# A change to a kernel

A Trainium2 kernel in Tile. Each change is traced through the code before it is run; then its result is given, and at the end why.

## The inputs

From the reference program:

~~~python
D_MODEL = 1024
BATCH = 1
SEQ = 512
DEPTH = 2
GRID_W = 64
CTX_LEN = 256
NA_HEADS = 8
HEAD_DIM = 64
NA_WIDTH = NA_HEADS * HEAD_DIM
WIN_H = 8
WIN_W = 16
SG_GROUPS = 4
SG_CHUNK = 128
SG_WIDTH = 512
D_FF = 2816
ROPE_THETA = 10000.0
EPS = 1e-6
N_MOD = 9
Q0, K0, V0 = 0, NA_WIDTH, 2 * NA_WIDTH
U0 = 3 * NA_WIDTH
VS0 = U0 + SG_WIDTH
G0 = VS0 + SG_WIDTH
IN_COLS = G0 + 2 * D_MODEL
kernel_name = "hybrid_na_gmlp_macaron_dit"
_drawn_inputs = setup_inputs
def setup_inputs(seed: int = 0) -> dict:
    key = jax.random.key(seed)
    ks = jax.random.split(key, 24)
    f32 = jnp.float32
    nrm = lambda k, shape, s: jax.random.normal(k, shape, f32) * s
    D, L = D_MODEL, DEPTH
    return {
        "x": nrm(ks[0], (BATCH, SEQ, D), 1.0),
        "c": nrm(ks[1], (BATCH, D), 1.0),
        "ctx": nrm(ks[2], (BATCH, CTX_LEN, D), 1.0),
        "c_ctx": nrm(ks[3], (D,), 1.0),
        "w_ada": nrm(ks[4], (L, D, N_MOD * D), 0.5 * D ** -0.5),
        "b_ada": nrm(ks[5], (L, N_MOD * D), 0.02),
        "norm_g": 1.0 + nrm(ks[6], (L, 3, D), 0.02),
        "w_ff1_up": nrm(ks[7], (L, D, 2 * D_FF), D ** -0.5),
        "w_ff1_down": nrm(ks[8], (L, D_FF, D), D_FF ** -0.5),
        "w_in": nrm(ks[9], (L, D, IN_COLS), D ** -0.5),
        "b_gate": nrm(ks[10], (L, 2 * D), 0.02),
        "rpb": nrm(ks[11], (L, NA_HEADS, 2 * WIN_H - 1, 2 * WIN_W - 1), 0.1),
        "ln_v_g": 1.0 + nrm(ks[12], (L, SG_WIDTH), 0.02),
        "ln_v_b": nrm(ks[13], (L, SG_WIDTH), 0.02),
        "w_s": nrm(ks[14], (L, SG_GROUPS, SG_CHUNK, SG_CHUNK), 0.5 * SG_CHUNK ** -0.5),
        "b_s": 1.0 + nrm(ks[15], (L, SG_GROUPS, SG_CHUNK), 0.02),
        "w_pa": nrm(ks[16], (L, NA_WIDTH, D), NA_WIDTH ** -0.5),
        "w_pb": nrm(ks[17], (L, SG_WIDTH, D), SG_WIDTH ** -0.5),
        "w_o": nrm(ks[18], (L, D, D), D ** -0.5),
        "w_ff2_up": nrm(ks[19], (L, D, 2 * D_FF), D ** -0.5),
        "w_ff2_down": nrm(ks[20], (L, D_FF, D), D_FF ** -0.5),
        "final_g": 1.0 + nrm(ks[21], (D,), 0.02),
    }
def setup_inputs(seed=0):
    import zlib
    import numpy as np
    out = dict(_drawn_inputs(seed))
    spreads = {}
    factors = {'ctx': 2.846,
     'norm_g': 7.295,
     'b_gate': 8.0,
     'rpb': 34.573,
     'ln_v_g': 31.945,
     'ln_v_b': 29.703,
     'b_s': 8.0,
     'final_g': 7.608}
    for name, (base, spread) in spreads.items():
        noise = np.random.default_rng([zlib.crc32(name.encode()), seed]).standard_normal(out[name].shape)
        drawn = base * np.exp(spread * noise) if base else spread * noise
        out[name] = __import__('jax').numpy.asarray(drawn.astype(out[name].dtype))
    for name, factor in factors.items():
        out[name] = (out[name] * factor).astype(out[name].dtype)
    return out
~~~

## The kernel

This version passes the check below. Parts that the changes do not touch are left out, as marked.

~~~python
import numpy as np
import concourse.bacc as bacc
import concourse.bass as bass
import concourse.tile as tile
from concourse import mybir
from concourse.bass_utils import run_bass_kernel_spmd
F32 = mybir.dt.float32
F32R = mybir.dt.float32r
AF = mybir.ActivationFunctionType
ALU = mybir.AluOpType
P = 128
D = 1024
KD = D // P
DEPTH = 2
NX = 512
NC = 256
T = NX + NC
# ... lines 18 to 20 left out
HD = 64
WIN_W = 16
F = 2816
NF = F // P
EPS = 1e-6
N_MOD = 9
MAINS = ((0, 4), (4, 4), (8, 4), (12, 4), (16, 4))
LAST = (20, 2)
# ... lines 29 to 35 stand in the diff
ROT = 8
EVERY = (2, 3)
LAG_T = 2
LEAD = 3
# ... lines 40 to 53 stand in the diff
HALVES = ((0, 256), (256, 256))
EVEN = ((0, H), (H, H))
LAT = (0, NX)
BOTH = (CTX, LAT)
C_ADA = 0
C_NORM = DEPTH * N_MOD * KD
C_GATE = C_NORM + DEPTH * 3 * KD
# ... lines 61 to 74 left out
def rope_tables():
    lat, _, _ = token_order()
# ... lines 77 to 109 left out
def layout(inp):
# ... lines 111 to 117 left out
    d["condb"] = np.broadcast_to(cond.T.reshape(2, 1, D), (2, P, D))
# ... lines 119 to 128 left out
    for l in range(DEPTH):
        for n in ("1", "2"):
            u = cols_units(a[f"w_ff{n}_up"][l])
            up.append(np.stack([u[:NF], u[NF:]], 1).reshape(2 * NF, P, D))
# ... lines 133 to 153 left out
    d["bt"] = np.concatenate([bias_layout(a["rpb"][l]) for l in range(DEPTH)], 0)
# ... lines 155 to 158 left out
    d["rope"] = rope_tables().reshape(P, 1024)
# ... lines 160 to 164 left out
class Unit:
    __slots__ = ("src", "n", "split", "raw", "hi", "lo")
    def __init__(self, src, n, split=True):
        self.src, self.n, self.split = src, n, split
        self.raw = self.hi = self.lo = None
    def loads(self):
# ... lines 171 to 187 stand in the diff
        self.at = {id(u): i for i, u in enumerate(units)}
        self.first_load, self.last_step = {}, {}
        for i, (u, _) in enumerate(self.load_of):
            self.first_load.setdefault(id(u), i)
        for i, (u, name) in enumerate(self.step_of):
            self.last_step[id(u), name] = i
        self.loaded = self.done = self.used = 0
        self.raw_live = self.w_live = 0
    def tile(self):
        return self.pool.tile([P, 1024], F32R, tag="wq", bufs=self.n_w, name="wq")
    def split(self, src, hi, lo, eng):
        self.nc.scalar.copy(out=hi, in_=src)
# ... lines 200 to 211 stand in the diff
        }[name]()
# ... lines 213 to 224 stand in the diff
            u.raw[0] = None
            self.raw_live -= 1
# ... lines 227 to 244 stand in the diff
        self.done += 1
        return True
    def next_load(self):
        if self.loaded == len(self.load_of) or self.raw_live >= self.room:
            return False
        u, i = self.load_of[self.loaded]
        raw = self.pool.tile([P, 1024], F32, tag="wraw", bufs=self.n_raw, name="wraw")
        if isinstance(u, Pair):
            self.nc.sync.dma_start(out=raw, in_=u.src[i])
            u.raw.append(raw)
        else:
            self.nc.sync.dma_start(out=raw[:, :u.n], in_=u.src[:, :u.n])
            u.raw = raw
        self.raw_live += 1
        self.loaded += 1
        return True
    def advance(self, most=1):
        while True:
            moved = most > 0 and self.next_step()
            most -= moved
            if not (self.next_load() or moved):
                return
    def until(self, u, name):
        at = self.last_step[id(u), name]
        self.advance(max(0, at + 1 - self.done))
        assert self.done > at, "weights not resident"
    def take(self, units):
        for u in units:
            assert u is self.units[self.used], "weights out of order"
            self.used += 1
            if isinstance(u, Unit):
                if u.split:
                    self.until(u, None)
                else:
                    self.advance(0)
                    assert u.raw is not None, "weights not resident"
    def drop(self, units):
# ... lines 282 to 288 stand in the diff
        self.advance(0)
    def drop_quarter(self, u, name):
        u.q[name] = None
        self.w_live -= 1
class Core:
    def __init__(self, nc, tc, pools, A):
        self.nc, self.tc, self.A = nc, tc, A
        self.const, self.wts, self.big, self.tmp, self.psum, self.dram = pools
        self.region_of, self.pool = None, None
        self.tasks = []
        self.side = []
        self.side2 = []
        self.side3 = []
# ... lines 302 to 307 stand in the diff
    def ps(self, name="ps"):
        return self.psum.tile([P, 512], F32, tag="ps", bufs=8, name=name)
    def sm(self, n, name, bufs=4):
        return self.tmp.tile([P, n], F32, tag=name, bufs=bufs, name=name)
# ... lines 312 to 319 stand in the diff
                cm = self.tc.tile_pool(name=name, bufs=1, reuse_waits="tile")
                self.pool = (cm, cm.__enter__())
            self.region_of = name
        return self.pool and self.pool[1]
    def task(self, units, gen, own=False):
        self.tasks.append((units, gen, own))
# ... lines 326 to 331 stand in the diff
                    next(side[0])
                except StopIteration:
                    side.pop(0)
    def drain(self):
        while self.side or self.side2:
            self.step()
    def later(self, make):
        self.side2.append(make())
        return
# ... lines 341 to 347 stand in the diff
            else:
                self.stream.take(us)
            for n in gen() or ():
                for _ in range(1 if n is None else n):
                    self.step()
                self.stream.advance(0 if self.hold else 1)
            self.stream.drop(us)
        self.drain()
        self.region(None)
    def mm3(self, out, groups, w, xs, first, last):
# ... lines 358 to 360 left out
        for g, (o, n) in enumerate(groups):
            nc.tensor.matmul(out[g][:, :n], lhsT=wh, rhs=xh[:, o:o + n], start=first, stop=False)
            nc.tensor.matmul(out[g][:, :n], lhsT=wh, rhs=xl[:, o:o + n], start=False, stop=False)
        for g, (o, n) in enumerate(groups):
            nc.tensor.matmul(out[g][:, :n], lhsT=wl, rhs=xh[:, o:o + n], start=False, stop=last)
    def block(self, out, groups, unit, ks, xs, every=4):
        n = len(ks)
        for i in range(n):
            w = (unit.hi[:, ks[i]:ks[i] + P], unit.lo[:, ks[i]:ks[i] + P])
            self.mm3(out, groups, w, xs[i], i == 0, i == n - 1)
            if (i + 1) % every == 0 and i + 1 < n:
                yield
    def setup(self):
        nc, A, const = self.nc, self.A, self.const
        self.cond = const.tile([P, 16], F32, name="cond")
        nc.scalar.dma_start(out=self.cond, in_=A["cond"].rearrange("p k c -> p (k c)"))
        eye = const.tile([P, P + 2], F32, name="eye")
        nc.scalar.dma_start(out=eye, in_=A["eye"])
        self.eye, self.sel2 = eye[:, :P], eye[:, P:]
        self.cols = const.tile([P, C_ALL], F32, name="cols")
        nc.scalar.dma_start(out=self.cols, in_=A["cols"])
        self.ones = const.tile([P, P], F32, name="ones")
        nc.vector.memset(self.ones, 1.0)
        self.silu_c = const.tile([P, 16], F32, name="silu_c")
# ... lines 385 to 391 left out
        self.scale1 = const.tile([P, KD], F32, name="scale1")
        nc.vector.tensor_scalar(
            out=self.scale1, in0=self.cols[:, C_ADA + KD:C_ADA + 2 * KD], scalar1=1.0, scalar2=None, op0=ALU.add
# ... lines 395 to 400 left out
        self.mods = [const.tile([P, N_MOD, 2, KD], F32, name=f"mods{l}") for l in range(DEPTH)]
        self.xs = self.dram.tile([KD, P, T], F32, name="xs")
        self.half_gate = const.tile([P, DEPTH * 16], F32, name="half_gate")
    def setup_late(self):
        nc = self.nc
        nc.vector.tensor_scalar(
            out=self.half_gate, in0=self.cols[:, C_GATE:C_GATE + DEPTH * 16], scalar1=0.5, scalar2=None, op0=ALU.mult
        )
    def tables(self):
        nc = self.nc
        pool = self.region("A")
        self.bt = [pool.tile([P, 1024], F32, tag=f"bt{i}", name="bt") for i in range(2)]
        self.rope = pool.tile([P, 1024], F32, name="rope")
        nc.sync.dma_start(out=self.rope, in_=self.A["rope"])
# ... lines 415 to 423 stand in the diff
        for c in range(2):
            self.nc.scalar.activation(out=self.condb[c], in_=self.condb[c], func=AF.Silu)
    def ada_units(self, l, idx):
        nc = self.nc
        m = self.mods[l][:, idx]
        conds = (0,) if l == DEPTH - 1 and idx >= 5 else (0, 1)
        def part(d, unit):
            for c in conds:
                if c:
                    yield
                nc.vector.scalar_tensor_tensor(
                    out=self.products, in0=unit.raw, scalar=1.0, in1=self.condb[c], op0=ALU.mult, op1=ALU.mult,
                    accum_out=m[:, c, d:d + 1],
                )
            self.stream.drop([unit])
            if d == KD - 1:
# ... lines 440 to 446 stand in the diff
        def post():
            b = self.cols[:, C_ADA + (l * N_MOD + idx) * KD:][:, :KD]
            for c in conds:
                nc.vector.tensor_tensor(out=m[:, c], in0=m[:, c], in1=b, op=ALU.add)
            if idx % 3 == 1:
                g = self.cols[:, C_NORM + (l * 3 + idx // 3) * KD:][:, :KD]
                for c in conds:
                    nc.vector.scalar_tensor_tensor(
                        out=m[:, c], in0=m[:, c], scalar=1.0, in1=g, op0=ALU.add, op1=ALU.mult
                    )
            if idx % 3 == 2:
                for c in conds:
                    nc.vector.tensor_scalar(out=m[:, c], in0=m[:, c], scalar1=0.5, scalar2=None, op0=ALU.mult)
        units = [Unit(self.A["ada"][(l * N_MOD + idx - 2) * KD + d], 1024, split=False) for d in range(KD)]
        return [((l, idx), ([u], lambda d=d, u=u: start(d, u), True)) for d, u in enumerate(units)]
    def extras(self, n):
        self.owed += n
        while self.owed >= 1:
            self.owed -= 1
            if self.extra:
                self.task(*self.extra.pop(0)[1])
    def require(self, l, idx):
        while self.extra and self.extra[0][0] <= (l, idx):
            self.task(*self.extra.pop(0)[1])
        def rest():
            while self.side3 and (l, idx) not in self.made:
                self.step()
        self.task([], rest)
    def mod(self, l, idx, d, grp):
        assert (l, idx) in self.made, (l, idx)
        return self.mods[l][:, idx, int(grp[0] >= NX), d:d + 1]
    @staticmethod
    def parts(grp):
        o, n = grp
        cut = min(max(NX - o, 0), n)
        return [(a, m, a - o) for a, m in ((o, cut), (o + cut, n - cut)) if m]
    def square(self, box, d, grp, eng=None, merge=True):
# ... lines 484 to 488 left out
        else:
            eng.tensor_tensor(out=sq, in0=x, in1=x, op=ALU.mult)
# ... lines 491 to 493 left out
        else:
            self.nc.gpsimd.tensor_tensor(out=sums[-1], in0=sums[-1], in1=sq, op=ALU.add)
    def rowsum(self, box, grp):
        n = grp[1]
        ps = self.ps("ss")
        tiles = box.pop(("sq", grp))
        for i, sq in enumerate(tiles):
            j = i % 4
            self.nc.tensor.matmul(
                ps[32 * j:32 * j + 32, :n], lhsT=self.ones[:, :32], rhs=sq, start=i < 4, stop=i + 4 >= len(tiles),
# ... lines 504 to 506 left out
    def rstd(self, box, grp, waits=(1, 1, 1), keep=False):
# ... lines 508 to 510 left out
        for _ in range(waits[0]):
# ... lines 512 to 515 left out
        for _ in range(waits[1]):
# ... lines 517 to 529 left out
        for _ in range(waits[2]):
# ... lines 531 to 542 left out
    def norm(self, l, i, box, h, grp, waits=(1, 1, 1), keep=False):
# ... lines 544 to 550 left out
        for d in range(KD + lag):
            if d < KD:
                us[d] = self.t3("nu")[:, :n]
                for p in self.parts(grp):
                    a, m, at = p
                    nc.vector.scalar_tensor_tensor(
                        out=us[d][:, at:at + m], in0=self.x[d][:, a:a + m], scalar=self.mod(l, 3 * i + 1, d, p),
                        in1=r[:, at:at + m], op0=ALU.mult, op1=ALU.mult,
# ... lines 559 to 564 left out
            if d >= lag:
                e = d - lag
                for p in self.parts(grp):
                    a, m, at = p
                    nc.vector.scalar_tensor_tensor(
                        out=hl[e][:, a:a + m], in0=us[e][:, at:at + m], scalar=self.mod(l, 3 * i, e, p),
                        in1=hh[e][:, a:a + m].bitcast(F32), op0=ALU.add, op1=ALU.subtract,
# ... lines 572 to 576 left out
    def combine(self, h):
        nc = self.nc
        hh, hl = h
        pool = self.region("F")
        tile = lambda name: pool.tile([P, T], F32R, tag="tw", bufs=3 * KQ, name=name)
        sub = lambda out, x, y: nc.vector.tensor_tensor(out=out, in0=x, in1=y, op=ALU.subtract)
        t = self.t = {"t42": [], "t3": [], "t1": []}
        lo, hi = slice(0, H), slice(H, T)
        for k in range(KQ):
            b = []
            for d in (k, k + KQ):
                b.append(self.t3("hb"))
                nc.gpsimd.tensor_tensor(out=b[-1], in0=hh[d].bitcast(F32), in1=hl[d].bitcast(F32), op=ALU.add)
            yield
            u, v = b
            sub(u[:, lo], u[:, hi], u[:, lo])
            sub(u[:, hi], v[:, hi], u[:, hi])
            sub(v[:, hi], v[:, hi], u[:, lo])
            sub(v[:, lo], v[:, lo], v[:, hi])
# ... lines 596 to 599 left out
                t["t3"].append((tile("t3h"), tile("t3l")))
            c = slice((k % 2) * H, (k % 2) * H + H)
            self.parted(u[:, hi], *(x[:, c] for x in t["t3"][-1]))
            t["t1"].append(u)
            yield
    def parted(self, src, hi, lo):
        self.nc.scalar.copy(out=hi, in_=src)
        self.nc.vector.tensor_tensor(out=lo, in0=src, in1=hi.bitcast(F32), op=ALU.subtract)
    def settle(self, h):
        while self.side2:
            self.step()
        for k, u in enumerate(self.t["t1"]):
            self.parted(u[:, :H], h[0][k][:, H:], h[1][k][:, H:])
        self.t["t1"] = None
    def operand(self, h, name, k):
        if name == "t3":
            tiles, o = self.t["t3"][k // 2], (k % 2) * H
        elif name in ("t2", "t4"):
            tiles, o = self.t["t42"][k], H * (name == "t2")
        else:
            row, o = {"b11": (k, 0), "t1": (k, H), "b21": (k + KQ, 0), "b22": (k + KQ, H)}[name]
            tiles = h[0][row], h[1][row]
# ... lines 622 to 627 stand in the diff
            wh, wl = w[:, k * P:(k + 1) * P], w[:, 512 + k * P:512 + (k + 1) * P]
            xh, xl = self.operand(h, other, k)
            nc.tensor.matmul(ps[:, :H], lhsT=wh, rhs=xh, start=first and k == 0, stop=False, skip_group_check=True)
            nc.tensor.matmul(ps[:, :H], lhsT=wh, rhs=xl, start=False, stop=False, skip_group_check=True)
            nc.tensor.matmul(
                ps[:, :H], lhsT=wl, rhs=xh, start=False, stop=last and k == KQ - 1, skip_group_check=True
            )
        self.stream.drop_quarter(pair, name)
    def new_h(self):
        return [self.t3("hh", F32R) for _ in range(KD)], [self.t3("hl", F32R) for _ in range(KD)]
    def split(self, name, src, grps):
        nc = self.nc
        hi = self.t3(name + "h", F32R)
        lo = self.t3(name + "l", F32R)
        o, n = grps[0][0], sum(g[1] for g in grps)
        nc.scalar.copy(out=hi[:, o:o + n], in_=src[:, o:o + n])
        nc.vector.tensor_tensor(
            out=lo[:, o:o + n], in0=src[:, o:o + n], in1=hi[:, o:o + n].bitcast(F32), op=ALU.subtract
        )
        return hi, lo
    def residual(self, l, idx, d, grp, ps):
        for p in self.parts(grp):
            o, n, at = p
            self.nc.vector.scalar_tensor_tensor(
                out=self.x[d][:, o:o + n], in0=ps[:, at:at + n], scalar=self.mod(l, idx, d, p), in1=self.x[d][:, o:o + n],
                op0=ALU.mult, op1=ALU.add,
            )
    def close(self, l, idx, units, xs, groups, box, after):
        ks = len(xs)
        def gen():
            left = list(units)
            self.nc.scalar.activation(out=self.sm(16, "nw")[:, :1], in_=self.ones[:, :1], func=AF.Sqrt)
            for gi, grp in enumerate(groups):
                if gi:
                    after(gi - 1)
                for d in range(KD):
                    ps = self.ps()
                    for k in range(ks):
                        i, c = divmod(d * ks + k, KD)
                        u = units[i]
                        if gi == 0 and u in left:
                            left.remove(u)
                            self.stream.take([u])
                        w = (u.hi[:, c * P:(c + 1) * P], u.lo[:, c * P:(c + 1) * P])
                        self.mm3([ps], [grp], w, xs[k](), k == 0, k == ks - 1)
                        if gi == len(groups) - 1 and c == KD - 1:
                            self.stream.drop([u])
                    self.residual(l, idx, d, grp, ps)
                    self.square(box, d, grp)
                    if gi == len(groups) - 1 and d >= HOLD:
                        self.hold = True
                    yield 2
            after(len(groups) - 1)
        self.task(units, gen, own=True)
    def opening(self, blocks, groups, h, done):
        def gen():
            out = [{} for _ in blocks]
            left = list(blocks)
            for gi, grp in enumerate(groups):
                self.drain_to(1 - gi)
                for o in out:
                    o[grp] = o[groups[0]][:, grp[0]:] if gi and groups == HALVES else self.ps()
                pairs = [(bi, k) for bi in range(len(blocks)) for k in range(KD)]
                pairs.sort(key=(lambda p: p[1]) if gi else (lambda p: (p[0] > 1, p[1])))
                for i, (bi, k) in enumerate(pairs):
                    u = blocks[bi]
                    if u in left:
                        left.remove(u)
                        self.stream.take([u])
                    self.mm3([out[bi][grp]], [grp], (u.hi[:, k * P:(k + 1) * P], u.lo[:, k * P:(k + 1) * P]),
# ... lines 698 to 700 left out
            self.stream.drop(blocks)
            done([[o[g] for g in ((groups[0],) if groups == HALVES else sorted(groups))] for o in out])
        self.task(blocks, gen, own=True)
    def drain_to(self, n):
        while len(self.side) > n:
            self.step()
    def ffn(self, l, f, groups, hbox, hgroups, xgroups, box, after, start=False):
        A = self.A
# ... lines 709 to 715 stand in the diff
        def act(j, out, grps):
            nc = self.nc
            s = self.t3("s")
            for gi, (o, n) in enumerate(grps):
                nc.scalar.activation(out=s[:, o:o + n], in_=out[0][gi][:, :n], func=AF.Silu)
                nc.vector.tensor_tensor(out=s[:, o:o + n], in0=s[:, o:o + n], in1=out[1][gi][:, :n], op=ALU.mult)
            g[j] = self.split("g", s, groups)
        def up_pair(j):
            nc = self.nc
            pair = ups[j][0]
            def gen():
                h = hbox["h"]
                if j == j0:
                    self.settle(h)
                self.stream.take([pair])
                x, y, z = self.ps("px"), self.ps("py"), self.ps("pz")
                c, e, s = self.t3("ce"), self.t3("ce"), self.t3("s")
                left, right = slice(0, H), slice(H, T)
                add = lambda out, p, t: nc.vector.tensor_tensor(out=out, in0=p[:, :H], in1=t, op=ALU.add)
                silu = lambda t: nc.scalar.activation(out=t, in_=t, func=AF.Silu)
                copy = lambda out, p: nc.scalar.copy(out=out, in_=p[:, :H])
                self.seven(pair, "a11", "b11", x, True, False, h)
                copy(c[:, left], x)
# ... lines 739 to 748 stand in the diff
                yield
                self.seven(pair, "s3", "t3", x, False, False, h)
                add(e[:, right], x, e[:, left])
# ... lines 752 to 767 stand in the diff
            def gen(u):
                grps = hgroups if seven and not start else groups
                ps = [self.ps() for _ in grps]
                yield from self.block(ps, grps, u, [k * P for k in range(KD)], list(zip(*hbox["h"])), UP_EVERY)
                out.append(ps)
                if len(out) == 2:
                    act(j, out, grps)
# ... lines 775 to 781 stand in the diff
                outs[1].append(out[2])
            self.opening(ups[0] + ups[1][:1], hgroups, lambda: hbox["h"], done)
        def begin():
            nc = self.nc
            blocks = ups[0] + ups[1][:1]
            held = {}
            def load(d):
                held[d] = [self.t3("ch") for _ in range(3)]
# ... lines 790 to 792 left out
            def raw(d):
                ch = held.pop(d)
# ... lines 795 to 805 left out
            def fin(d):
                ps, t = held.pop(d)
# ... lines 808 to 811 left out
                nc.vector.tensor_scalar(
                    out=self.mods[0][:, 0, :, d], in0=ps[:, 256:258], scalar1=self.cols[:, C_ADA + d:C_ADA + d + 1],
                    scalar2=None, op0=ALU.add,
                )
                nc.vector.tensor_scalar(
                    out=self.mods[0][:, 1, :, d], in0=ps[:, 258:260], scalar1=self.scale1[:, d:d + 1],
                    scalar2=self.cols[:, C_NORM + d:C_NORM + d + 1], op0=ALU.add, op1=ALU.mult,
                )
            def gen():
                stream = self.stream
                load(0)
                stream.room = 1
                stream.advance(0)
                load(1)
                stream.room = 2
                stream.advance(0)
                for d in range(KD):
                    for grp in groups:
                        self.square(box, d, grp, nc.vector if grp == CTX else None, False)
                hbox["h"] = self.new_h()
                norms = [self.norm(0, 0, box, hbox["h"], grp, (0, 1, 1), True) for grp in groups]
                step = lambda: [next(n) for n in norms]
                step()
                step()
                stream.advance(1)
                raw(0)
                stream.advance(1)
                step()
                fin(0)
                step()
                step()
                load(2)
                raw(1)
                stream.advance(1)
                stream.take(blocks)
                out = [[self.ps() for _ in groups] for _ in blocks]
                hh, hl = hbox["h"]
                load(3)
                for k in range(KD):
                    for i, (u, ps) in enumerate(zip(blocks, out)):
                        w = (u.hi[:, k * P:(k + 1) * P], u.lo[:, k * P:(k + 1) * P])
                        self.mm3(ps, groups, w, (hh[k], hl[k]), k == 0, k == KD - 1)
                        if i == 0 and k + 1 < KD:
                            fin(k + 1)
                            step()
                            step()
                    if k + 2 < KD:
                        raw(k + 2)
                    if k + 4 < KD:
                        load(k + 4)
                    elif k + 4 == KD:
                        stream.room = stream.n_raw - 1
                    yield 0
                stream.drop(blocks)
                act(0, out[:2], groups)
# ... lines 867 to 869 left out
                self.conditions()
                self.silu_conditions()
                self.side2.append(self.combine(hbox["h"]))
            self.task(blocks, gen, own=True)
        def down(p):
            if p == 0:
                self.require(l, idx)
            f0, m = MAINS[p]
            for d in range(KD):
                u = Unit(A[f"dm{p}"][base * KD + d], m * P)
                def gen(d=d, u=u):
                    ps = [self.ps() for _ in groups]
                    yield from self.block(ps, groups, u, [k * P for k in range(m)], [g[f0 + k] for k in range(m)], DOWN_EVERY)
                    for gi, grp in enumerate(groups):
                        self.residual(l, idx, d, grp, ps[gi])
# ... lines 885 to 902 stand in the diff
        nc = self.nc
        first = {}
        gain = lambda d: self.cols[:, C_FIN + d:C_FIN + d + 1]
        def slot(d, grp):
            i = d % 3
            if i == 0:
# ... lines 909 to 918 left out
        def scaled(d, grp, r):
            o, n = grp
            nc.vector.scalar_tensor_tensor(
                out=slot(d, grp), in0=self.x[d][:, o:o + n], scalar=gain(d), in1=r, op0=ALU.mult, op1=ALU.mult
            )
            out(d, grp)
        def steps(gi):
            grp = o, n = groups[gi]
# ... lines 927 to 935 left out
            for d in range(AT_END):
                scaled(d, groups[0], first["r"])
            yield
            next(gen)
            for d in range(AT_END, KD):
                scaled(d, groups[0], first["r"])
# ... lines 942 to 946 left out
    def mixing(self, l, hbox, hgroups, xgroups, box, after):
        nc, A = self.nc, self.A
        groups = (LAT, CTX)
        qgroups = groups if l == 0 else (LAT,)
# ... lines 951 to 959 left out
        def rope(kind, g, out, grps):
            even, odd = out
            cos, sin = self.rope[:, :NX], self.rope[:, NX:]
            re, ro = self.t3("re"), self.t3("ro")
            cut = ROT * ROWS
            parts = ((0, NX, 0),) if kind == "k" else ((cut, NX - cut, 0), (0, cut, NX - cut))
# ... lines 966 to 969 left out
            for dst, x0, x1, op in ((re, cos, sin, ALU.subtract), (ro, sin, cos, ALU.add)):
# ... lines 971 to 987 left out
        def qk(kind, g):
# ... lines 989 to 998 left out
            if (kind, g) == ("k", 0):
                third = unit(0)
                def done(out):
# ... lines 1002 to 1016 left out
        def values(g):
            us = [unit(8 + 2 * g + s) for s in range(2)]
            def gen():
                v = st["v"][g] = [self.t3("v", F32R) for _ in range(4)]
                for tc in range(T // P):
                    ps = self.ps()
                    by_token(us, lambda t: t[:, tc * P:(tc + 1) * P], ps, 0)
                    for hh, m in ((0, 2), (2, 2)) if tc % 3 == 1 else ((0, 4),):
                        i, o = divmod(4 * tc + hh, 6)
                        to = v[i][:, o * P:(o + m) * P].rearrange("p (a z b) -> p a z b", z=2, b=HD)
                        src = ps[:, hh * HD:(hh + m) * HD].rearrange("p (a b) -> p a b", b=HD)
# ... lines 1028 to 1034 left out
        def restack(head):
# ... lines 1036 to 1042 left out
            bt = self.bt[head % 2]
# ... lines 1044 to 1060 left out
        def scores(item):
            head, lat, i = item["id"]
            qs, ka, kb = item["stack"]
            bt = self.bt[head % 2]
# ... lines 1065 to 1096 left out
        def turn(item):
# ... lines 1098 to 1103 left out
            src = ps[:, :n].rearrange("p (a b) -> p a b", b=P)
            nc.scalar.copy(out=pt[:, :m, 0], in_=src)
            item["pt"], item["ps"] = pt, src
        def remains(item):
            pt, src = item["pt"], item["ps"]
            m = item["n"] // P
            nc.vector.tensor_tensor(out=pt[:, :m, 1], in0=src, in1=pt[:, :m, 0].bitcast(F32), op=ALU.subtract)
        def weighted(item):
# ... lines 1112 to 1132 left out
            if not lat:
                parts = ((0, P, NX + i * P),)
            elif i == 3:
                parts = ((0, cut, NX - cut), (cut, P - cut, 0))
            else:
                parts = ((0, P, i * P + cut),)
# ... lines 1139 to 1190 left out
        def gating_loads():
            self.wsx = self.pool[1].tile([P, 4, 2, P], F32R, tag="wsx", name="wsx")
            self.off = self.pool[1].tile([P, 512], F32, tag="off", name="off")
# ... lines 1194 to 1197 left out
            ps = self.ps("off")
# ... lines 1199 to 1221 left out
        def vs_half(half):
            us = [unit(16 + 2 * half + s) for s in range(2)]
            def gen():
                tiles = st["vs"][half] = [self.t3("vs") for _ in range(wide // 384 + (wide % 384 > 0))]
# ... lines 1226 to 1237 left out
        def gate(n, vh, vl):
            lng = self.cols[:, C_LNG + l * 4:][:, :4]
            for gp in range(2):
# ... lines 1241 to 1253 left out
                for j in range(2):
# ... lines 1255 to 1260 left out
                    nc.gpsimd.tensor_tensor(out=u, in0=u, in1=s, op=ALU.mult)
        def gating():
# ... lines 1263 to 1278 left out
            nc.gpsimd.tensor_tensor(out=self.off, in0=self.off, in1=bs, op=ALU.add)
# ... lines 1280 to 1286 left out
            nc.vector.tensor_scalar(out=var, in0=var, scalar1=EPS, scalar2=None, op0=ALU.add)
# ... lines 1288 to 1290 left out
            nc.vector.tensor_tensor(out=q, in0=r, in1=r, op=ALU.mult)
            nc.vector.tensor_tensor(out=q, in0=q, in1=var, op=ALU.mult)
            nc.vector.tensor_scalar(out=q, in0=q, scalar1=-0.5, scalar2=1.5, op0=ALU.mult, op1=ALU.add)
            nc.vector.tensor_tensor(out=r, in0=r, in1=q, op=ALU.mult)
            yield
            held = None
            for n in range(n_ch + 1):
                pair = None
                if n < n_ch:
                    t = self.t3("vn")
                    for half in range(2):
                        nc.vector.tensor_scalar(
                            out=t[:, 256 * half:256 * half + 256], in0=part(n, half), scalar1=ag[:, n, 0:1],
                            scalar2=r[:, n:n + 1], op0=ALU.subtract, op1=ALU.mult,
                        )
                    pair = self.split("vn", t, ((0, 512),))
# ... lines 1307 to 1310 left out
                held = pair
            st["vs"].clear()
        def gates(d):
            for s, un in enumerate((unit(20 + d), unit(28 + d))):
                def gen(s=s, un=un):
                    ps = [self.ps() for _ in qgroups]
                    yield from self.block(ps, qgroups, un, ks, list(zip(*h())), EVERY[l])
                    if d == KD - 1 and s:
                        self.drain()
                        h()[0].clear()
                        h()[1].clear()
                        st["ab"] = [self.split("oa", st["oa"].pop(i), ((0, wide),)) for i in range(4)]
                    t = self.t3("ga")
                    b = self.half_gate[:, l * 16 + 8 * s + d:][:, :1]
                    for gi, (o, n) in enumerate(qgroups):
                        nc.scalar.activation(out=t[:, o:o + n], in_=ps[gi][:, :n], func=AF.Tanh, bias=b, scale=0.5)
# ... lines 1327 to 1332 stand in the diff
        def merge(d):
            un = Unit(A["pab"][l * KD + d], 1024)
            def gen():
                m = st["g", 0, d]
                for s in range(2):
                    ps = [self.ps() for _ in qgroups]
                    yield from self.block(ps, qgroups, un, ks[4 * s:4 * s + 4], st["ab"][4 * s:4 * s + 4], 2)
                    t = st.pop(("g", s, d))
                    for gi, (o, n) in enumerate(qgroups):
                        nc.vector.scalar_tensor_tensor(
                            out=t[:, o:o + n], in0=t[:, o:o + n], scalar=1.0, in1=ps[gi][:, :n], op0=ALU.add, op1=ALU.mult
                        )
                    if s:
                        nc.vector.tensor_tensor(out=m[:, :wide], in0=m[:, :wide], in1=t[:, :wide], op=ALU.add)
# ... lines 1347 to 1352 stand in the diff
                if d == 0:
                    self.x = [None] * KD
                for e in ([0, 1] if d == 0 else [d + 1] if d + 1 < KD else []):
                    self.x[e] = self.t3("x")
                    nc.gpsimd.dma_start(out=self.x[e][:, :wide], in_=self.xs[e][:, :wide])
                ps = [self.ps() for _ in qgroups]
# ... lines 1359 to 1363 left out
            self.task([un], gen)
        self.task([], lambda: self.tables())
        qk("k", 0)
        qk("q", 0)
        self.task([], lambda: spill())
        self.task([], lambda: gating_loads())
        values(0)
        self.task([], lambda: self.background(attention()))
# ... lines 1372 to 1374 left out
        self.task([], lambda: gating_setup())
# ... lines 1376 to 1378 left out
        vs_half(1)
        self.task([], lambda: self.background(gating()))
        for d in range(KD):
            gates(d)
        self.task([], lambda: join())
        for d in range(KD):
# ... lines 1385 to 1390 stand in the diff
def program(nc, tc, A):
    from contextlib import ExitStack
    with ExitStack() as es:
        pools = [
            es.enter_context(tc.tile_pool(name="const", bufs=1)),
            es.enter_context(tc.tile_pool(name="wts", bufs=1)),
            es.enter_context(tc.tile_pool(name="big", bufs=1)),
            es.enter_context(tc.tile_pool(name="tmp", bufs=1)),
            es.enter_context(tc.tile_pool(name="psum", bufs=8, space=bass.MemoryType.PSUM)),
# ... lines 1400 to 1407 stand in the diff
            core.extra = [s for l in range(DEPTH) for i in range(2 if l == 0 else 0, N_MOD) for s in core.ada_units(l, i)]
            def then(l, i, groups, sums=False):
                def after(gi):
                    if gi == 0:
                        hbox["h"] = core.new_h()
                    core.background(core.norm(l, i, box, hbox["h"], groups[gi], WAITS[gi]))
                    if gi and sums:
                        core.background(core.later(lambda: core.combine(hbox["h"])))
                return after
            for l in range(DEPTH):
                grps, sgrps = ((LAT, CTX), EVEN) if l == 0 else ((LAT,), HALVES)
                core.ffn(l, 0, (LAT, CTX), hbox, EVEN, BOTH, box, then(l, 1, BOTH), start=l == 0)
                core.mixing(l, hbox, BOTH, sgrps, box, then(l, 2, sgrps, l == 0))
                after = then(1, 0, EVEN, True) if l == 0 else core.finish(HALVES, box)
                core.ffn(l, 1, grps, hbox, sgrps, EVEN if l == 0 else HALVES, box, after)
            core.run()
def launch(d):
    nc = bacc.Bacc("TRN2", target_bir_lowering=False, num_devices=1, dynamic_dma_scratch_size=2048)
    A = {n: nc.dram_tensor(n, a.shape, F32, kind="ExternalInput").ap() for n, a in d.items()}
    A["out"] = nc.dram_tensor("out", (KD, P, NX), F32, kind="ExternalOutput").ap()
# ... lines 1428 to 1430 left out
def kernel(**inputs):
    lat, _, _ = token_order()
# ... lines 1433 to 1436 left out
~~~

## The check

Each version is built for the chip and then run in the instruction-level simulator with its race detector on. The run must end, and the outputs must be finite and agree with the reference within bounds. A version can fail by a data race, a semaphore race, a deadlock, NaN or inf, wrong values, a read of memory that it has not written, or a refusal by the build. The simulator fills memory that was never written with NaN and refuses most reads of bytes that still belong to an earlier tile. Tile gives a tile its slot at its first write; tiles of one tag take their slots in the order in which the code first writes them, while other ready work may be reordered; a deadlock over slots is found when the kernel is built.

## Change 1, to the kernel above

~~~diff
--- before.py
+++ after.py
@@ -29,7 +29,7 @@
 H = T // 2
 KQ = KD // 2
 QUARTERS = ("a11", "a12", "s2", "s1", "s3", "s4", "a22")
-ON_POOL = ("a12", "a22")
+ON_POOL = ("s1", "a22")
 O_LAST = 3
 MASKED = -1e30
 BIG = 3e38
@@ -40,14 +40,15 @@
 FIRST = (2, 1, 2)
 UP_EVERY = 2
 DOWN_EVERY = 2
-EXTRAS = (0.88, 0.7, 0.8, 0)
+EXTRAS = (0.65, 0.65, 0.85, 0)
+MIX_EXTRAS = (1, 0.7)
 QUIET = 5
-START_EXTRAS = 1.05
+START_EXTRAS = 1.2
+STANDARD = (5, 2)
 HOLD = 5
 WAITS_END = (1, 2, 3)
 AT_END = 5
 HOLD_END = 4
-DOWN_SHARE = 0.5
 LAG_W = 4
 WAITS = ((1, 2, 3), (3, 2, 2))
 CTX = (NX, NC)
@@ -171,17 +172,19 @@
         return 1
     def steps(self):
         return (None,) if self.split else ()
+    def tiles(self):
+        return 1 if self.n <= 512 else 2
 class Pair:
-    __slots__ = ("src", "raw", "q", "s3")
+    __slots__ = ("src", "raw", "q", "s3", "begun")
     def __init__(self, src):
-        self.src, self.raw, self.q, self.s3 = src, [], {}, None
+        self.src, self.raw, self.q, self.s3, self.begun = src, [], {}, None, False
     def loads(self):
         return 2
     def steps(self):
         return QUARTERS
 class Stream:
-    def __init__(self, nc, pool, units, n_raw, n_w):
-        self.nc, self.pool, self.units = nc, pool, units
+    def __init__(self, nc, pool, region, units, n_raw, n_w):
+        self.nc, self.pool, self.region, self.units = nc, pool, region, units
         self.n_raw, self.n_w, self.room = n_raw, n_w, n_raw - 1
         self.load_of = [(u, i) for u in units for i in range(u.loads())]
         self.step_of = [(u, name) for u in units for name in u.steps()]
@@ -200,12 +203,10 @@
         eng.tensor_tensor(out=lo, in0=src, in1=hi.bitcast(F32), op=ALU.subtract)
     def quarter(self, u, name):
         nc = self.nc
+        self.begin(u)
         a, b = u.raw
         left = lambda t: t[:, :512]
         right = lambda t: t[:, 512:]
-        add = lambda out, x, y, op: nc.vector.tensor_tensor(out=out, in0=x, in1=y, op=op)
-        if name == "s2":
-            add(left(a), left(b), left(a), ALU.subtract)
         src = {
             "a11": lambda: left(a), "a12": lambda: right(a), "s2": lambda: left(a), "s1": lambda: left(b),
             "s3": lambda: u.s3, "s4": lambda: right(a), "a22": lambda: right(b),
@@ -213,12 +214,9 @@
         w = u.q[name] = self.tile()
         self.split(src, left(w), right(w), nc.gpsimd if name in ON_POOL else nc.vector)
         if name == "a11":
-            u.s3 = self.pool.tile([P, 512], F32, tag="s3", bufs=1, name="s3")
-            add(u.s3, left(a), left(b), ALU.subtract)
-        elif name == "a12":
-            add(left(b), left(b), right(b), ALU.add)
-        elif name == "s1":
-            add(right(a), right(a), left(a), ALU.subtract)
+            self.sum(left(a), left(b), left(a), ALU.subtract)
+        elif name == "s2":
+            self.sum(right(a), right(a), left(a), ALU.subtract)
         elif name == "s3":
             u.s3 = None
         elif name == "s4":
@@ -227,18 +225,32 @@
         elif name == "a22":
             u.raw[1] = None
             self.raw_live -= 1
+            if self.done + 1 < len(self.step_of):
+                n = self.step_of[self.done + 1][0]
+                if isinstance(n, Pair) and len(n.raw) == 2:
+                    self.begin(n)
+    def sum(self, out, x, y, op):
+        self.nc.vector.tensor_tensor(out=out, in0=x, in1=y, op=op)
+    def begin(self, u):
+        if not u.begun:
+            u.begun = True
+            a, b = (t[:, :512] for t in u.raw)
+            u.s3 = self.region("F").tile([P, 512], F32, tag="s3", name="s3")
+            self.sum(u.s3, a, b, ALU.subtract)
+            self.sum(b, b, u.raw[1][:, 512:], ALU.add)
     def next_step(self):
         if self.done == len(self.step_of):
             return False
         u, name = self.step_of[self.done]
-        need = 1 if name else 2
+        need = 1 if name else u.tiles()
         if self.loaded < self.first_load[id(u)] + u.loads() or self.w_live + need > self.n_w:
             return False
         if name:
             self.quarter(u, name)
         else:
-            u.hi, u.lo = self.tile(), self.tile()
-            self.split(u.raw[:, :u.n], u.hi[:, :u.n], u.lo[:, :u.n], self.nc.gpsimd)
+            t = [self.tile() for _ in range(need)]
+            u.hi, u.lo = t[0][:, :u.n], (t[1] if need > 1 else t[0][:, 512:])[:, :u.n]
+            self.split(u.raw[:, :u.n], u.hi, u.lo, self.nc.gpsimd)
             u.raw = None
             self.raw_live -= 1
         self.w_live += need
@@ -282,7 +294,7 @@
         for u in units:
             if u.split:
                 u.hi = u.lo = None
-                self.w_live -= 2
+                self.w_live -= u.tiles()
             else:
                 u.raw = None
                 self.raw_live -= 1
@@ -302,6 +314,7 @@
         self.made = {(0, 0), (0, 1)}
         self.extra = []
         self.owed = 0
+        self.tail = []
         self.hold = False
     def t3(self, name, dt=F32):
         return self.big.tile([P, T], dt, tag="t3", bufs=self.n_t3, name=name)
@@ -312,8 +325,7 @@
     def region(self, name):
         if name != self.region_of:
             if self.pool is not None:
-                assert not self.side3
-                self.condb = self.products = self.bt = self.rope = self.wsx = self.off = None
+                self.bt = self.rope = self.wsx = self.off = None
                 self.pool[0].__exit__(None, None, None)
             self.pool = None
             if name:
@@ -326,6 +338,9 @@
     def background(self, gen):
         self.side.append(gen)
     def step(self):
+        if self.tail:
+            do = self.tail.pop(0)
+            do and do()
         for side in (self.side2, self.side, self.side3):
             if side:
                 try:
@@ -341,7 +356,7 @@
         yield
     def run(self):
         units = [u for us, _, _ in self.tasks for u in us]
-        self.stream = Stream(self.nc, self.wts, units, self.n_raw, self.n_w)
+        self.stream = Stream(self.nc, self.wts, self.region, units, self.n_raw, self.n_w)
         for us, gen, own in self.tasks:
             if own:
                 us = []
@@ -415,9 +430,8 @@
         for bt in self.bt:
             nc.gpsimd.memset(bt[:, 768:], 0.0)
     def conditions(self):
-        pool = self.region("F")
-        self.condb = [pool.tile([P, 1024], F32, tag=f"condb{c}", name="condb") for c in range(2)]
-        self.products = pool.tile([P, 1024], mybir.dt.bfloat16, name="products")
+        self.condb = [self.const.tile([P, 1024], F32, name=f"condb{c}") for c in range(2)]
+        self.products = self.const.tile([P, 1024], mybir.dt.bfloat16, name="products")
         for c in range(2):
             self.nc.sync.dma_start(out=self.condb[c], in_=self.A["condb"][c])
     def silu_conditions(self):
@@ -440,7 +454,6 @@
                 yield
                 post()
                 self.made.add((l, idx))
-            yield
         def start(d, unit):
             self.stream.take([unit])
             self.side3.append(part(d, unit))
@@ -622,6 +635,9 @@
         return tuple(t[:, o:o + H] for t in tiles)
     def seven(self, pair, name, other, ps, first, last, h):
         nc = self.nc
+        while self.stream.loaded < self.stream.first_load[id(pair)] + 2 and self.side3:
+            self.step()
+            self.stream.advance(0)
         self.stream.until(pair, name)
         w = pair.q[name]
         for k in range(KQ):
@@ -709,7 +725,7 @@
         base = l * 2 + f
         idx = 6 * f + 2
         seven = len(groups) > 1
-        j0 = NF if not seven else 3 if start else 2
+        j0 = STANDARD[not start] if seven else NF
         ups = [[Unit(A["up"][(base * NF + j) * 2 + s], 1024) for s in range(2)] if j < j0 else
                [Pair(A["up"][(base * NF + j) * 2:(base * NF + j) * 2 + 2])] for j in range(NF)]
         g = {}
@@ -739,10 +755,10 @@
                 yield
                 self.seven(pair, "a12", "b21", y, True, True, h)
                 add(s[:, left], y, c[:, left])
-                silu(s[:, left])
                 yield
                 self.seven(pair, "s2", "t2", x, False, False, h)
                 copy(c[:, right], x)
+                silu(s[:, left])
                 yield
                 self.seven(pair, "s1", "t1", z, True, False, h)
                 copy(e[:, left], z)
@@ -752,16 +768,17 @@
                 yield
                 self.seven(pair, "s4", "b22", z, False, True, h)
                 add(s[:, right], z, c[:, right])
+                yield
+                self.seven(pair, "a22", "t4", x, False, True, h)
+                nc.vector.tensor_tensor(out=s[:, left], in0=s[:, left], in1=x[:, :H], op=ALU.mult)
                 silu(s[:, right])
-                yield
-                self.seven(pair, "a22", "t4", x, False, True, h)
-                nc.vector.tensor_tensor(out=s[:, right], in0=s[:, right], in1=e[:, right], op=ALU.mult)
-                nc.vector.tensor_tensor(out=s[:, left], in0=s[:, left], in1=x[:, :H], op=ALU.mult)
-                c = e = None
-                g[j] = self.split("g", s, groups)
+                def product():
+                    nc.vector.tensor_tensor(out=s[:, right], in0=s[:, right], in1=e[:, right], op=ALU.mult)
+                def parts():
+                    g[j] = self.split("g", s, groups)
+                self.tail += [None, product, parts]
                 yield
             self.task([pair], gen, own=True)
-            self.extras(2 * (START_EXTRAS if start and j < 6 else EXTRAS[base]))
         outs = [[] for _ in range(NF)]
         def up(j):
             out = outs[j]
@@ -775,7 +792,8 @@
                 yield
             for u in ups[j][1:] if j == 1 else ups[j]:
                 self.task([u], lambda u=u: gen(u))
-                self.extras(START_EXTRAS if start and j < 6 else EXTRAS[base])
+                if start:
+                    self.extras(START_EXTRAS)
         def first():
             def done(out):
                 act(0, out[:2], hgroups if seven else groups)
@@ -885,18 +903,14 @@
                     yield
                 self.task([u], gen)
                 if p < len(MAINS) - 1 or d < QUIET:
-                    self.extras(EXTRAS[base] * DOWN_SHARE)
-        if not start and self.extra:
-            self.task([], lambda: self.conditions())
+                    self.extras(EXTRAS[base])
         j = 0
         for p, (f0, m) in enumerate(MAINS):
             while j <= f0 + m if p < len(MAINS) - 1 else j < NF:
                 (up_pair(j) if j >= j0 else up(j)) if j else begin() if start else first()
-                if j == 0 and not start and self.extra:
-                    self.task([], lambda: self.silu_conditions())
                 j += 1
             down(p)
-        self.require(*((l, 7) if f == 0 else (l + 1, 1)))
+        self.require(*((l, 4) if f == 0 else (l + 1, 1)))
         units = [Unit(A["dl"][base * LAST[1] + k], 1024) for k in range(LAST[1])]
         self.close(l, idx, units, [lambda k=k: g[LAST[0] + k] for k in range(LAST[1])], xgroups, box, after)
     def finish(self, groups, box):
@@ -1327,6 +1341,7 @@
                     st["g", s, d] = t
                     yield
                 self.task([un], gen)
+                self.extras(MIX_EXTRAS[0])
         def join():
             st["ab"] += [self.split("ob", st["u"].pop(i), ((0, wide),)) for i in range(4)]
             st["m"] = {}
@@ -1347,6 +1362,7 @@
                 st["m"][d] = self.split("m", m, ((0, wide),))
                 yield
             self.task([un], gen)
+            self.extras(MIX_EXTRAS[1])
         def project(d):
             un = Unit(A["om"][l * KD + d], (KD - O_LAST) * P)
             def gen():
@@ -1385,6 +1401,7 @@
             merge(d)
         for d in range(KD):
             project(d)
+        self.require(l, 7)
         us = [Unit(A["ol"][l * O_LAST + k], 1024) for k in range(O_LAST)]
         n = KD - O_LAST
         self.close(l, 5, us, [lambda k=k: st["m"][n + k] for k in range(O_LAST)], xgroups, box, after)
@@ -1400,8 +1417,8 @@
             es.enter_context(tc.tile_pool(name="dram", bufs=1, space=bass.MemoryType.DRAM)),
         ]
         core = Core(nc, tc, pools, A)
-        core.n_t3 = 37
-        core.n_raw, core.n_w = 5, 9
+        core.n_t3 = 36
+        core.n_raw, core.n_w = 6, 9
         hbox, box = {}, {}
         with tc.manual_schedule():
             core.setup()
~~~

### Trace

**Step 1. The hunks.**
1. Constants: `ON_POOL`, extras rates, `MIX_EXTRAS`, `STANDARD = (5, 2)`; `DOWN_SHARE` goes.
2. `Unit.tiles`, `Pair.begun`, `Stream` takes `region`.
3. `quarter`, `sum`, `begin`: in-place sums over `wraw` tiles; `s3` moves from `wts` to region "F".
4. `next_step` and `drop`: a unit with n ≤ 512 takes one `wq` slot.
5. `tail` in `Core.step`; `region` loses an assert.
6. `condb` and `products` move to `const`.
7. `ada_units` loses a yield; `seven` gains a wait loop.
8. `up_pair`: silus move; the product and the g split are deferred to `tail`.
9. `conditions` calls go; `require` indices move; mixing queues extras.
10. `n_t3` 37 to 36 (tag t3), `n_raw` 5 to 6 (tag wraw).

**Step 2. Do the in-place quarter sums still give the same operands?** Call the four quarters A11, A12 (in `a`) and A21, A22 (in `b`).
- `begin` forms s3 = A11 − A21, then left(b) = A21 + A22 = S1.
- After the a11 split, `self.sum(left(a), left(b), left(a), ALU.subtract)` makes S2 = S1 − A11.
- a12 is split from the untouched right(a).
- After the s2 split, right(a) becomes A12 − S2 = S4.
- s1 reads left(b), s3 reads `u.s3`, s4 reads right(a), a22 reads the untouched right(b).

The old code gave the same values. Each overwrite follows the instructions that read the old bytes, and Tile tracks those pairs.

**Step 3. `begin` ahead of time.** At a22, `self.step_of[self.done + 1][0]` is the next unit, because `done` has not moved yet. `begin(n)` runs only if both raws are issued. The s3 tag has one slot; the current pair dropped its s3 at step "s3", two quarters earlier. The slot is free by program order.

**Step 4. Can `self.region("F")` close region "A" while attention needs it?** The Pairs that follow a mixing block belong to l=0, f=1. With `STANDARD[not start]` = 2, four standard Units (8 `wq` tiles) precede them, and `step_of` is ordered. Those Units follow the mixing units. `gates(7)` with s=1 calls `self.drain()` before merge, which ends attention and gating. The first Pair step needs 8 + 1 ≤ 9 slots, so it cannot come before the `ol` units are split. By then `bt`, `rope`, `wsx` and `off` have no printed later use. This closes on `self.drain()`.

**Step 5. `condb` and `products`.** They are now created once, in `begin()`'s generator, before any queued ada part runs: `self.conditions()` and `self.silu_conditions()` stand at its end, and extras are first queued after the j=1 tasks. The writers of `condb` are the DMA and the in-place Silu, under the same names. The bytes are written before use.

**Step 6. One-slot units.** For m = 4, n = 512: hi is `t[0][:, :512]` and lo is `t[0][:, 512:][:, :512]`, disjoint halves of 1024. For m = 2 none exist in MAINS. `drop` subtracts the same `u.tiles()`. The books balance.

**Step 7. Space.** At the region "F" peak the changes are: const +8192 +2048; F −10240 +2048 (s3); wts −2048 +4096; t3 −3072. The net is +1024 bytes. The large named parts are t3 110592, wraw 24576, wq 36864, tw 36864, s3 2048, condb and products 10240: 221184 bytes, or 216 KiB. With a 2048-byte scratch the limit is about 227,200 if the setting shrinks the carveout, which leaves about 6,000 bytes for small constants. The visible ones (cols near 1 KiB, eye 520, ones 512, mods 1152, the rest small) come to about 3.5 KiB. Some tiles are in omitted lines, so the total cannot be formed exactly.

**Step 8. Does `g[j]` exist before `down` reads it?** The tail gets `[None, product, parts]`. The last yield of pair j pops None; the next pair's first yield pops `product`, its second `parts`. For p=0 pairs run to j=4, and down(0) needs g[0..3]. g[3] is made during j=4. For p=4 the tail of j=21 runs during down(4), which reads g[16..19]. The values exist in time.

**Step 9. Are 36 t3 slots enough with the deferral?** `new_h` holds 8 hh + 8 hl = 16 tiles, and `x` holds 8 (mixing reloads them with `self.t3("x")`), so 24 stay throughout an ffn. Pair sums t42 and t3 live in tag tw, and the t1 tiles are released in `settle`.
- First trips: at the end of j=4, g[0..3] = 8, plus c, e, s = 3: 24 + 8 + 3 = 35. It fits.
- Middle: before down(1) j=8 holds g[4..7] = 8 and c, e, s: 35 again.
- Last: before down(4) the loop is `while ... j < NF`. j=16 was already made before down(3), so j=17..21 run with g[16] live and nothing of g[16..] consumed.

Now j=21 by hand:
- g[16..19] = 8, with s20 and e20 pending: 34.
- `copy(c[:, left], x)` writes c21: 35. The yield pops `product`; e20 goes: 34.
- `add(s[:, left], y, c[:, left])` writes s21: 35.
- The yield pops `parts`: `split` writes gh (36) and then gl (37), while s20 is still the source of gl.

The 37th tile needs a slot. s20 is freed only after gl's own subtraction. c21 is freed only after `add(s[:, right], z, c[:, right])` in the s4 section, s21 later still, and h is read by all remaining `seven` calls.

**Step 10. Could it resolve by reordering?** Even with `parts` completed, j=21 has g[16..20] = 10 and c21, s21: 36. Then `copy(e[:, left], z)` first writes e21 while c21 is still to be read in s4: 24 + 10 + 3 = 37. h is needed for s3, s4 and a22 of this very pair, and g[16..19] by down(4), whose matmuls follow. No release precedes this demand on any order. The old code at the same point also needs 24 + 10 + 3 = 37 and had 37 slots, so the count agrees with the passing constant exactly.

**Step 11. Is any of the 24 uncertain?** The initial allocation of `x` in l=0, f=0 is in omitted lines. In l=0, f=1 the x tiles visibly come from `self.t3("x")`, `seven` is true (two groups) and j=21 is a Pair, so the shortage stands there regardless.

**Step 12. Other places.** In `seven` the loop stops when side3 empties, and `until` still asserts. The silu moves stay behind their adds. The PSUM starts and stops are unchanged.

**Step 13. Weighing.** The shortage of one t3 slot is certain on every schedule and is found while slots are assigned at build. The space total is the only rival, and its growth at the region "F" peak is 1 KiB with the printed parts fitting. The forecast is a deadlock over t3 slots at the last up pairs: the write waits for a tile whose release stands behind it.

Verdict before the run: it deadlocks (chance of passing: 7 in 100).

### Result

The version deadlocked.

~~~text
DeadlockException: Deadlock detected!
Tile gl_1043 (needed by I-1045, InstTensorTensor from kernel.py::660) is waiting for a slot of tag 't3' of pool 'big' (bufs=36); all of that tag's slots are held by gh_1042, gh_637, gh_741, gh_908, gl_638, gl_742, gl_909, hb_666, hb_745, hb_807, hb_868, hh_158, hh_159, hh_160, hh_161, hh_162, hh_163, hh_164, hh_165, hl_166, hl_167, hl_168, hl_169, hl_170, hl_171, hl_172, hl_173, s_1037, x_100, x_102, x_104, x_90, x_92, x_94, x_96, x_98.
Tile wraw_1138 (needed by I-1139, InstDMACopy from kernel.py::268) is waiting for a slot of tag 'wraw' (without tag= or offset=, a tile's tag is its name) of pool 'wts' (bufs=6); all of that tag's slots are held by wraw_1011, wraw_1096, wraw_772, wraw_854, wraw_873, wraw_952.
If the tiles on a line above must be live at the same time, raise bufs= for their tag or give some of them another tag.
  line 1450, in kernel: got = np.asarray(launch(layout(inputs))).reshape(D, NX)
  line 1445, in launch: with tile.TileContext(nc) as tc:
~~~

## Trying a fix

All 36 `t3` slots are held: 8 `x`, 8 `hh`, 8 `hl`, 4 `hb`, gh/gl of three products, `gh_1042` and `s_1037`; `gl_1043` is the 37th. The `hb` tiles are the t1 halves, kept until `settle`, which overwrites h and so must follow the last standard pair. `STANDARD = (5, 2)` postpones it from j=3 to j=5, while g[0..4] accumulate before down(0). That demand is 24 + 4 + 10 + 1 = 39. The `wraw_1138` line is a second waiter behind this stop. `n_t3 = 36` is a further slip: at j=21, 24 + 10 + c, e, s need 37, and splitting g[20] needs 37 too. The repair needs an earlier settle and 37 slots. Their 3072 bytes come from one `wraw` slot, since 39 slots leave too little space. Pairs 3 and 4 must then queue the extras that the standard units queued.

~~~diff
--- before.py
+++ after.py
@@ -45,5 +45,5 @@
 QUIET = 5
 START_EXTRAS = 1.2
-STANDARD = (5, 2)
+STANDARD = (3, 2)
 HOLD = 5
 WAITS_END = (1, 2, 3)
@@ -780,4 +780,6 @@
                 yield
             self.task([pair], gen, own=True)
+            if start and j < 5:
+                self.extras(2 * START_EXTRAS)
         outs = [[] for _ in range(NF)]
         def up(j):
@@ -1418,6 +1420,6 @@
         ]
         core = Core(nc, tc, pools, A)
-        core.n_t3 = 36
-        core.n_raw, core.n_w = 6, 9
+        core.n_t3 = 37
+        core.n_raw, core.n_w = 5, 9
         hbox, box = {}, {}
         with tc.manual_schedule():
~~~

At j=2 the demand is 24 + 5 + 6 + 1 = 36, and the late pairs peak at exactly 37. The printed space total at the region "F" peak equals that of the passing kernel. Extras still total 8 before down(0), in bursts of at most three. The main risk is the stream's room of 4 raw tiles, where a burst could trip "weights not resident"; another is a fault in the deferred tail hidden until now. Chance of passing: 74 in 100.

The patched version passed the check.

The run confirms that the fault is gone; the patched version was not run on a chip. The patch cures it for the check, but gives up the 5 in `STANDARD`, the sixth `wraw` slot and the cut to 36 `t3` slots. "At j=21, 24 + 10 + c, e, s need 37" is not established: `h` rows 0 to 3 have their last read at s1, before `e` is written. Neither is the need of 37 for g[20], so it is not shown that `n_t3 = 36` "is a further slip". The demand of 36 at j=2 would fit 36 slots as well, so the return of `STANDARD` to 3 is what removes the reported fault. No hunk was tested alone.

## Why change 1 failed

The deciding rule is the task's: a tile gets its slot at its first write, so a slot must come free from work that does not itself wait for that write. At block 3 of the opening block the `hb` tiles wait for `settle` at block 5, `g[3]` waits for `down(0)`, and `s` waits for the very subtraction that writes `gl`.

The old value 3 protected the passing kernel: its peak at block 2 was 24 + 5 + 4 + 3 = 36 of 37 slots.

On a chip. The build stops while the instructions are being ordered, so no program exists and nothing reaches a chip.

The trace in hindsight. The outcome was right, but by a wrong place: step 13 put the deadlock "at the last up pairs", while the message shows block 3 of the opening block. Step 8's "For p=0 pairs run to j=4" and "g[3] is made during j=4" fail there, since `j0` is 5 and `act` makes `g[3]` at block 3. Step 9's first trip, "35. It fits.", counted a pair at block 4 and left out the four `hb`; block 3 of the opening block needs 37.

Steps 9 and 10 do not establish a shortage at the last pairs. `operand` takes `t2`, `t3` and `t4` from the `tw` tiles, so after a12 only s1 and s4 of a pair read `h`; "h is read by all remaining `seven` calls" and "h is needed for s3, s4 and a22 of this very pair" are false. In block 21 rows 0 to 3 of `h`, eight tiles, have their last read at s1, before `copy(e[:, left], z)`, so "No release precedes this demand on any order", the count 24 + 10 + 3 = 37 as a need, and step 13's "certain on every schedule" are unsupported.

The split of `g[20]` stands before s1 in the code, but those matmuls do not read it and run on another engine, and `tc.manual_schedule()` fixes the order only within each engine. Whether 36 slots would also fail there was not run. Step 11's doubt is settled: the eight `x` hold `t3` slots. Its "the shortage stands there regardless" is unsupported for the same reason, and step 9's "24 stay throughout an ffn" fails in block 21 after s1. Step 7's space doubt about the failing version is not settled by the patched version's pass, since the patched version has another total.

To carry over. When a change moves the block at which held tiles are released, or cuts the slots of their tag, recount the live tiles at every block, in each variant of the loop and not only at its last trip.
